# A change to a kernel

A Trainium2 kernel in Tile. Each change is traced through the code before it is run; then its result is given, and at the end why.

## The inputs

From the reference program:

~~~python
D_MODEL = 1024
BATCH = 1
SEQ = 1024
DEPTH = 2
N_MIXERS = 4
RMS_EPS = 1e-6
NEG = -1e30
D_FF = -(-(8 * D_MODEL) // (3 * 256)) * 256
HEAD_DIM = 64
ATT_HEADS = D_MODEL // HEAD_DIM
ROPE_DIM = HEAD_DIM // 4
ROPE_THETA = 500000.0
S5_GROUP = 16
S5_GROUPS = D_MODEL // S5_GROUP
S5_STATE = 64
S5_DT_MIN = 1e-3
S5_DT_MAX = 1e-1
DIL_PATTERNS = ((128, 1), (512, 4), (2048, 16))
DIL_BLOCK = 128
HGRN_HEAD_DIM = 128
HGRN_HEADS = D_MODEL // HGRN_HEAD_DIM
HGRN_CHUNK = 64
MOBA_BLOCK = 256
MOBA_TOPK = 3
MOBA_Q_CHUNK = 32
kernel_name = "hybrid_s5_dilated_hgrn2_moba_trunk"
~~~

The reference program's inputs, by name, type and shape:

~~~text
x: float32 [1, 1024, 1024]
positions: int32 [1, 1024]
norm_mix: float32 [2, 1024]
norm_ffn: float32 [2, 1024]
norm_final: float32 [1024]
s5_a_re: float32 [1, 64, 64]
s5_a_im: float32 [1, 64, 64]
s5_log_dt: float32 [1, 64]
s5_b_re: float32 [1, 64, 64, 16]
s5_b_im: float32 [1, 64, 64, 16]
s5_c_re: float32 [1, 64, 16, 64]
s5_c_im: float32 [1, 64, 16, 64]
s5_d: float32 [1, 1024]
s5_w_glu: float32 [1, 1024, 2048]
s5_b_glu: float32 [1, 2048]
dil_w_qkv: float32 [1, 1024, 3072]
dil_w_o: float32 [1, 1024, 1024]
hgrn_w_in: float32 [0, 1024, 4096]
hgrn_lower_bound: float32 [2, 1024]
hgrn_norm: float32 [0, 128]
hgrn_w_o: float32 [0, 1024, 1024]
moba_w_qkv: float32 [0, 1024, 3072]
moba_w_o: float32 [0, 1024, 1024]
ffn_w_gate_up: float32 [2, 1024, 5632]
ffn_w_down: float32 [2, 2816, 1024]
~~~

## The kernel

This version passes the check below. Parts that the changes do not touch are left out, as marked.

~~~python
import math
from contextlib import ExitStack
import numpy as np
import concourse.bass as bass
import concourse.tile as tile
from concourse import mybir
F32 = mybir.dt.float32
F32R = mybir.dt.float32r
I32 = mybir.dt.int32
AF = mybir.ActivationFunctionType
ALU = mybir.AluOpType
PSUM = bass.MemoryType.PSUM
DRAM = bass.MemoryType.DRAM
D = 1024
S = 1024
NT = 8
DFF = 2816
NF = DFF // 128
HEADS = 16
EPS = 1e-6
NEG = -1e30
MAGIC = 12582912.0
LOG2E = 1.4426950408889634
LN2_HI = 0.693359375
LN2_LO = -2.12194440e-4
TWO_PI_1 = 6.28125
TWO_PI_2 = float(np.float32(2 * math.pi - 6.28125))
TWO_PI_3 = 2 * math.pi - 6.28125 - TWO_PI_2
PI_SAFE = 3.1415925
ROPE_THETA = 500000.0
def shape_constants():
    ident = np.eye(128, dtype=np.float32)
    i16 = np.tile(np.eye(16, dtype=np.float32), (8, 1))
    p = np.arange(128)[:, None]
    u = np.arange(1024)[None, :]
    delta = p + 896 - u
    c = ((delta >= 0) & (delta <= 128)).astype(np.float64)
    c += (delta >= 0) & (delta % 4 == 0) & (delta <= 512)
    c += (delta >= 0) & (delta % 16 == 0) & (delta <= 2048)
    lc = np.where(c > 0, 8.0 * np.log(np.maximum(c, 1.0)), NEG).astype(np.float32)
# ... lines 41 to 46 stand in the diff
    top = ExitStack()
    const = top.enter_context(tc.tile_pool(name="const", bufs=1))
    wpool = top.enter_context(tc.tile_pool(name="wpool", bufs=3))
    zpool = top.enter_context(tc.tile_pool(name="zpool", bufs=16))
    cnt = [0]
    def uid(s):
        cnt[0] += 1
        return f"{s}_{cnt[0]}"
    cur = {}
    def B4(name, dt=F32, shape=(128, 1024)):
        return cur["big"].tile(list(shape), dt, tag="b4", name=uid(name))
    def Z4(name, dt=F32, shape=(128, 1024)):
        return zpool.tile(list(shape), dt, tag="z4", name=uid(name))
    def T2(name, dt=F32, shape=(128, 512)):
        return cur["t2"].tile(list(shape), dt, tag="t2", name=uid(name))
    def dump(name, ap):
        if dbg is not None and name in dbg:
            nc.sync.dma_start(dbg[name], ap)
    def copy(o, i):
        A.activation(o, i, AF.Copy)
    cst = const.tile([128, 152], F32, name="cst")
    nc.sync.dma_start(cst, a["cst"])
    ident, i16, inv = cst[:, 0:128], cst[:, 128:144], cst[:, 144:152]
    vec = const.tile([128, 56], F32, name="vec")
# ... lines 71 to 76 left out
    def load_w(src, g=None, view=(8, 128)):
        raw = wpool.tile([128, 1024], F32, tag="raw", name=uid("wraw"), bufs=2)
        hi = whl.tile([128, 1024], F32R, tag="whi", name=uid("whi"), bufs=3)
        lo = whl.tile([128, 1024], F32R, tag="wlo", name=uid("wlo"), bufs=3)
        for dst, s in src:
            nc.sync.dma_start(dst(raw), s)
        if g is not None:
            r3 = raw.rearrange("p (k c) -> p k c", k=view[0])
            G.tensor_tensor(r3, r3, g.unsqueeze(2).to_broadcast([128, view[0], view[1]]), op=ALU.mult)
        copy(hi, raw)
        V.tensor_sub(lo, raw, hi.bitcast(F32))
        return hi, lo
    def w_cols(w, c0):
        return [(lambda r: r.rearrange("p (k c) -> p k c", k=8),
                 w[:, c0:c0 + 128].rearrange("(k p) c -> p k c", p=128))]
    def w_rows(w, k):
        return [(lambda r: r, w[k * 128:(k + 1) * 128, :])]
    def mm3(ps, lh, ll, rh, rl, first, last):
        T.matmul(ps, lh, rh, start=first, stop=False)
        T.matmul(ps, lh, rl, start=False, stop=False)
        T.matmul(ps, ll, rh, start=False, stop=last)
    def sincos(pool, shape, theta, tag):
        n = pool.tile(shape, F32, name=tag + "_n")
        V.tensor_scalar(n, theta, 1.0 / (2 * math.pi), MAGIC, op0=ALU.mult, op1=ALU.add)
        V.tensor_scalar(n, n, MAGIC, None, op0=ALU.subtract)
        for cst in (TWO_PI_1, TWO_PI_2, TWO_PI_3):
            V.scalar_tensor_tensor(theta, n, -cst, theta, op0=ALU.mult, op1=ALU.add)
        V.tensor_scalar(theta, theta, PI_SAFE, -PI_SAFE, op0=ALU.min, op1=ALU.max)
        V.scalar_tensor_tensor(n, theta, -1.0, theta, op0=ALU.mult, op1=ALU.max)
        co = pool.tile(shape, F32, name=tag + "_c")
        si = pool.tile(shape, F32, name=tag + "_s")
        A.activation(si, theta, AF.Sin)
        A.activation(co, n, AF.Sin, bias=halfpi, scale=-1.0)
        return co, si
    def exp_acc(pool, shape, x, tag):
        n = pool.tile(shape, F32, name=tag + "_n")
        r = pool.tile(shape, F32, name=tag + "_r")
        q = pool.tile(shape, F32, name=tag + "_q")
        e = pool.tile(shape, I32, name=tag + "_e")
        V.tensor_scalar(r, x, -87.0, 88.0, op0=ALU.max, op1=ALU.min)
        V.tensor_scalar(n, r, LOG2E, MAGIC, op0=ALU.mult, op1=ALU.add)
        V.tensor_scalar(n, n, MAGIC, None, op0=ALU.subtract)
        V.scalar_tensor_tensor(r, n, -LN2_HI, r, op0=ALU.mult, op1=ALU.add)
        V.scalar_tensor_tensor(r, n, -LN2_LO, r, op0=ALU.mult, op1=ALU.add)
        V.tensor_scalar(e, n, 127.0, 8388608.0, op0=ALU.add, op1=ALU.mult)
        V.tensor_scalar(q, r, 1.0 / 5040, None, op0=ALU.mult)
# ... lines 123 to 125 left out
        V.scalar_tensor_tensor(o, q, 1.0, e.bitcast(F32), op0=ALU.add, op1=ALU.mult)
        return o
    s5 = ExitStack()
    cur["big"] = s5.enter_context(tc.tile_pool(name="big5", bufs=25))
    sm = s5.enter_context(tc.tile_pool(name="sm", bufs=1))
# ... lines 131 to 173 left out
    for tl in (rho, bbd, kbuf, sst):
# ... lines 175 to 183 left out
    bglu, g_mix1, g_ffn, dsk, g_mix0 = vec[:, 0:16], vec[:, 16:24], (vec[:, 24:32], vec[:, 32:40]), vec[:, 40:48], vec[:, 48:56]
# ... lines 185 to 192 left out
    V.tensor_scalar(n0, n0, MAGIC, None, op0=ALU.subtract)
# ... lines 194 to 229 left out
    pt = sm.tile([128, 2, 4, 32], F32, name="pt")
    for lo_, n in ((1, 1), (2, 2), (4, 4)):
        src = pw[:, :, 1:1 + n]
        mr = pw[:, 0, lo_:lo_ + 1].to_broadcast([128, n, 32])
        mi = pw[:, 1, lo_:lo_ + 1].to_broadcast([128, n, 32])
        dst = pw[:, :, lo_ + 1:lo_ + 1 + n]
# ... lines 236 to 250 left out
        A.activation(junk, X[j], AF.Square, accum_out=ss[:, j:j + 1])
    V.tensor_scalar(ss, ss, 1.0 / D, EPS, op0=ALU.mult, op1=ALU.add)
    G.tensor_tensor(rs0, ss, mhalf, op=ALU.pow)
    tabs = [[None, None], [None, None]]
    def st_tab(h):
# ... lines 256 to 258 left out
        qs = slice(16 * h, 16 * h + 16)
# ... lines 260 to 263 left out
        for k in range(1, 6):
# ... lines 265 to 267 left out
            t1, t2 = tt[:, 0, :, :n], tt[:, 1, :, :n]
# ... lines 269 to 276 left out
    def st_ct():
# ... lines 278 to 285 left out
        pv = PT("pv")
# ... lines 287 to 301 left out
        for hf in range(2):
# ... lines 303 to 313 left out
        for hf in range(2):
# ... lines 315 to 319 left out
    def st_p(t):
        qs = slice(4 * t, 4 * t + 4)
# ... lines 322 to 339 left out
    def st_g(t):
        qs = slice(4 * t, 4 * t + 4)
# ... lines 342 to 352 left out
    def st_k(t):
        qs = slice(4 * t, 4 * t + 4)
# ... lines 355 to 373 left out
    def st_e(t):
        qs = slice(4 * t, 4 * t + 4)
# ... lines 376 to 386 left out
    def st_rot(t):
# ... lines 388 to 391 left out
        def ev(ri):
            return E[:, ri].rearrange("p q (s m) -> p q s m", s=2)
# ... lines 394 to 402 left out
    def st_s(t):
        qs = slice(4 * t, 4 * t + 4)
# ... lines 405 to 431 left out
    def st_y(t):
        sd, U, T0, GG = sst[t % 2], Us.pop(t), Ts.pop(t), Gs.pop(t)
        Y = pey.tile([128, 2, 4, 128], F32, tag="ey", name=uid("Y"))
        for e in range(2):
            for q in range(4):
                T.matmul(Y[:, e, q], U[:, 2 * q + e], T0[:, 2 * q + e], start=(q == 0), stop=False)
            for q in range(4):
                for ri in range(2):
                    T.matmul(Y[:, e, q], sd[64 * e:64 * e + 64, ri, q, 0:128],
                             GG[64 * e:64 * e + 64, ri, q].rearrange("p d c -> p (d c)"),
                             start=False, stop=(ri == 1 and q == 3))
        Z = B4("Z", shape=(128, 8, 4, 2, 16))
        for e in range(2):
            A.activation(Z[:, :, :, e].rearrange("m i q c -> m q i c"),
                         Y[:, e].rearrange("m q (i c) -> m q i c", c=16), AF.Gelu_apprx_tanh)
        Zs[t] = Z
    def st_z(t):
        Z = Zs.pop(t)
        zh = Z4(f"zh{t}", F32R)
        ps = []
        for hf in range(2):
            p = PT("pZ")
            for ii in range(4):
                T.transpose(p[:, ii * 128:(ii + 1) * 128], Z[:, 4 * hf + ii].rearrange("m q e c -> m (q e c)"), ident)
            copy(zh[:, 512 * hf:512 * hf + 512], p)
            ps.append(p)
        ZH.append(zh)
        Zp[t] = ps
    def st_zl(t):
        zl = Z4(f"zl{t}", F32R)
        for hf, p in enumerate(Zp.pop(t)):
            cs = slice(512 * hf, 512 * hf + 512)
            V.tensor_sub(zl[:, cs], p, ZH[t][:, cs].bitcast(F32))
        ZL.append(zl)
        dump(f"z{t}", ZH[t].bitcast(F32))
        dump(f"zl{t}", zl.bitcast(F32))
# ... lines 468 to 471 left out
    ms = tc.manual_schedule()
# ... lines 473 to 478 left out
    for t in range(NT + 2):
        if t < NT:
            st_rot(t)
        if t + 1 < NT:
            st_pt(t + 1)
        if t + 2 < NT:
            st_p(t + 2)
        if t < NT:
            st_k(t)
        if t + 1 < NT:
            st_e(t + 1)
        if t > 1:
            st_zl(t - 2)
        if t + 2 < NT:
            st_u(t + 2)
        if 0 < t <= NT:
            st_y(t - 1)
        if t < NT:
            st_s(t)
            st_t0(t)
        if 0 < t <= NT:
            st_z(t - 1)
        if t + 1 < NT:
            st_g(t + 1)
        if t == 2:
            st_tab(1)
        if t < 4:
            st_x(2 * t)
            st_x(2 * t + 1)
    ms.__exit__(None, None, None)
# ... lines 509 to 515 stand in the diff
    pm = ff.enter_context(tc.tile_pool(name="pm", bufs=8, space=PSUM))
    def PB(name):
        return pm.tile([128, 512], F32, tag="b", name=uid(name))
    def half(ap, hf):
        return ap[:, 512 * hf:512 * hf + 512]
    HH, HL = [], []
    acc = B4("acc0")
    accv = acc.rearrange("p (m i) -> p i m", i=8)
    for m in range(NT):
        ps = [[PB("glu") for _ in range(2)] for _ in range(2)]
        for vg in range(2):
            w = load_w(w_cols(a["s5_w_glu"][0], 1024 * vg + 128 * m))
            for hf in range(2):
                for k in range(NT):
                    ks = slice(128 * k, 128 * k + 128)
                    mm3(ps[hf][vg], w[0][:, ks], w[1][:, ks], half(ZH[k], hf), half(ZL[k], hf), k == 0, k == NT - 1)
        hh = B4(f"hh{m}", F32R)
        hl = hlp.tile([128, 1024], F32R, tag="hl", name=uid("hl"))
        xt = B4("xtl")
        nc.sync.dma_start(xt, xts[m])
        for hf in range(2):
            sg = T2("sg")
            A.activation(sg, ps[hf][1], AF.Sigmoid, bias=bglu[:, 8 + m:9 + m])
            V.scalar_tensor_tensor(sg, ps[hf][0], bglu[:, m:m + 1], sg, op0=ALU.add, op1=ALU.mult)
            V.tensor_add(sg, sg, half(xt, hf))
            sg3 = sg.rearrange("p (i m) -> p i m", i=4)
            hs = slice(4 * hf, 4 * hf + 4)
            hv = hh.rearrange("p (m i) -> p i m", i=8)[:, hs]
            lv = hl.rearrange("p (m i) -> p i m", i=8)[:, hs]
            copy(hv, sg3)
            V.tensor_sub(lv, sg3, hv.bitcast(F32))
            if m == 0:
                A.activation(accv[:, hs], sg3, AF.Square)
            else:
                A.activation(sg, sg, AF.Square)
                G.tensor_add(accv[:, hs], accv[:, hs], sg3)
        HH.append(hh)
        HL.append(hl)
        dump(f"h0_{m}", hh.bitcast(F32))
    def rstd_compact(acc, nm):
        p = PB("st")
        for b in range(8):
            T.matmul(p[:, b:b + 1], acc[:, 128 * b:128 * b + 128], ones_c, start=True, stop=True)
        ms = rpool.tile([128, 8], F32, name=nm + "_ms")
        V.tensor_scalar(ms, p[:, 0:8], EPS, None, op0=ALU.add)
        r = rpool.tile([128, 8], F32, name=nm + "_r")
        G.tensor_tensor(r, ms, mhalf, op=ALU.pow)
        return r
    def rstd_bcast(acc, nm):
        r = rstd_compact(acc, nm)
        rb = B4(nm + "rb")
        for hf in range(2):
            p = PB("rb")
            for b in range(4):
                c = 4 * hf + b
                T.matmul(p[:, 128 * b:128 * b + 128], r[:, c:c + 1].to_broadcast([128, 128]), ident, start=True, stop=True)
            copy(half(rb, hf), p)
        return rb
    def gate_up(layer, acc):
# ... lines 575 to 578 left out
        for m in range(NF):
            ps = [[PB("gu") for _ in range(2)] for _ in range(2)]
            for vg in range(2):
                ww = load_w(w_cols(w, DFF * vg + 128 * m), g)
                for hf in range(2):
                    for k in range(NT):
                        ks = slice(128 * k, 128 * k + 128)
                        mm3(ps[hf][vg], ww[0][:, ks], ww[1][:, ks], half(HH[k], hf), half(HL[k], hf), k == 0, k == NT - 1)
            if rb is None:
                rb = rstd_bcast(acc, f"ffn{layer}")
            hd = Z4(f"hid{layer}_{m}") if m < 16 else B4(f"hid{layer}_{m}")
            for hf in range(2):
                s_ = T2("s_")
                V.tensor_mul(s_, ps[hf][0], half(rb, hf))
                V.tensor_mul(half(hd, hf), ps[hf][1], half(rb, hf))
                A.activation(s_, s_, AF.Silu)
                G.tensor_mul(half(hd, hf), half(hd, hf), s_)
            hid.append(hd)
        return hid
    def split_half(src, hf):
        h_, l_ = T2("sh", F32R), T2("sl", F32R)
        copy(h_, half(src, hf))
        V.tensor_sub(l_, half(src, hf), h_.bitcast(F32))
        return h_, l_
    def down_feature(src, w, acc, tag):
        nk = len(src)
        for hf in range(2):
            ps = [PB("dn") for _ in range(8)]
            for k0 in range(0, nk, 2):
                ws_ = [load_w(w_rows(w, k)) for k in (k0, k0 + 1)]
                ss_ = [split_half(src[k], hf) for k in (k0, k0 + 1)]
                for m in range(NT):
                    for i in range(2):
                        k = k0 + i
                        mm3(ps[m], ws_[i][0][:, 128 * m:128 * m + 128], ws_[i][1][:, 128 * m:128 * m + 128],
                            ss_[i][0], ss_[i][1], k == 0, k == nk - 1)
            for m in range(NT):
                tmp = T2("dtmp")
                V.tensor_add(tmp, ps[m], half(HH[m], hf).bitcast(F32))
                V.tensor_add(tmp, tmp, half(HL[m], hf).bitcast(F32))
                copy(half(HH[m], hf), tmp)
                V.tensor_sub(half(HL[m], hf), tmp, half(HH[m], hf).bitcast(F32))
                if m == 0:
                    A.activation(half(acc, hf), tmp, AF.Square)
                else:
                    A.activation(tmp, tmp, AF.Square)
                    G.tensor_add(half(acc, hf), half(acc, hf), tmp)
                if hf == 1:
                    dump(f"{tag}_{m}", HH[m].bitcast(F32))
    hid = gate_up(0, acc)
    acc = B4("acc1")
    down_feature(hid, a["ffn_w_down"][0], acc, "h1")
    rs1 = rstd_compact(acc, "mix1")
# ... lines 632 to 641 stand in the diff
    nc.sync.dma_start(posi, a["positions"][0].rearrange("(t p) -> p t", p=128))
    posf = am.tile([128, 8], F32, name="posf")
    V.tensor_copy(posf, posi)
    th = am.tile([128, 8, 8], F32, name="th")
    V.tensor_mul(th, posf.unsqueeze(2).to_broadcast([128, 8, 8]), inv.unsqueeze(1).to_broadcast([128, 8, 8]))
    rc, rsn = sincos(am, [128, 8, 8], th, "rope")
    wqkv = a["dil_w_qkv"][0]
    O = [None] * 8
    def w_qk(p, kq):
        ks = slice(512 * kq, 512 * kq + 512)
        r = []
        for x in range(2):
            c0 = 1024 * x + 128 * p
            r.append((lambda rw, x=x: rw.rearrange("p (k x c) -> p k x c", k=4, x=2)[:, :, x],
                      wqkv[ks, c0:c0 + 128].rearrange("(k p) c -> p k c", p=128)))
        return r
    def w_v(p, kq):
        ks = slice(512 * kq, 512 * kq + 512)
        c0 = 2048 + 128 * p
        return [(lambda rw: rw.rearrange("p (k c) -> p k c", k=4),
# ... lines 662 to 811 stand in the diff
    identr = const.tile([128, 128], F32R, name="identr")
    copy(identr, ident)
    wd = a["ffn_w_down"][1]
    for hf in range(2):
        ps = [[PB("fin") for _ in range(2)] for _ in range(4)]
        for k0 in range(0, NF, 2):
            ws_ = [load_w(w_rows(wd, k)) for k in (k0, k0 + 1)]
            ss_ = [split_half(hid[k], hf) for k in (k0, k0 + 1)]
            for tt in range(4):
                ts_ = slice(128 * tt, 128 * tt + 128)
                for ch in range(2):
                    for i in range(2):
                        mm3(ps[tt][ch], ss_[i][0][:, ts_], ss_[i][1][:, ts_], half(ws_[i][0], ch), half(ws_[i][1], ch),
                            k0 + i == 0, False)
        for tt in range(4):
            t0 = 512 * hf + 128 * tt
            for k in range(NT):
                for hx in (HH, HL):
                    T.matmul(ps[tt][k // 4][:, 128 * (k % 4):128 * (k % 4) + 128], hx[k][:, t0:t0 + 128], identr,
                             start=False, stop=(hx is HL and k % 4 == 3))
            fs = rpool.tile([128, 4], F32, tag="fs", name=uid("fs"), bufs=2)
            for ch in range(2):
                jk = T2("jk")
                A.activation(jk, ps[tt][ch], AF.Square, accum_out=fs[:, ch:ch + 1])
            V.tensor_add(fs[:, 2:3], fs[:, 0:1], fs[:, 1:2])
            V.tensor_scalar(fs[:, 2:3], fs[:, 2:3], 1.0 / D, EPS, op0=ALU.mult, op1=ALU.add)
            G.tensor_tensor(fs[:, 3:4], fs[:, 2:3], mhalf[:, 0:1], op=ALU.pow)
            ot = B4("ot")
            for ch in range(2):
                V.scalar_tensor_tensor(half(ot, ch), ps[tt][ch], fs[:, 3:4], half(gf, ch), op0=ALU.mult, op1=ALU.mult)
            nc.sync.dma_start(out[0, t0:t0 + 128, :], ot)
    ff.close()
    top.close()
_INS = ["x", "positions", "norm_mix", "norm_ffn", "norm_final", "s5_a_re", "s5_a_im", "s5_log_dt", "s5_b_re",
        "s5_b_im", "s5_c_re", "s5_c_im", "s5_d", "s5_w_glu", "s5_b_glu", "dil_w_qkv", "dil_w_o", "ffn_w_gate_up",
        "ffn_w_down"]
def kernel(**inputs):
# ... lines 849 to 854 left out
    for name, arr in data.items():
        arrays[f"in_{name}_dram"] = arr
        aps[name] = nc.dram_tensor(f"in_{name}_dram", arr.shape, mybir.dt.from_np(arr.dtype), kind="ExternalInput").ap()
# ... lines 858 to 862 left out
~~~

## The check

Each version is built for the chip and then run in the instruction-level simulator with its race detector on. The run must end, and the outputs must be finite and agree with the reference within bounds. A version can fail by a data race, a semaphore race, a deadlock, NaN or inf, wrong values, a read of memory that it has not written, or a refusal by the build. The simulator fills memory that was never written with NaN and refuses most reads of bytes that still belong to an earlier tile. Tile gives a tile its slot at its first write; tiles of one tag take their slots in the order in which the code first writes them, while other ready work may be reordered; a deadlock over slots is found when the kernel is built.

## Change 1, to the kernel above

~~~diff
--- before.py
+++ after.py
@@ -41,6 +41,67 @@
     inv = (np.float32(ROPE_THETA) ** (-np.arange(0, 16, 2, dtype=np.float32) / np.float32(16))).astype(np.float32)
     inv = np.broadcast_to(inv[None, :], (128, 8))
     return {"cst": np.ascontiguousarray(np.concatenate([ident, i16, inv], axis=1)), "lc": lc}
+class Steps:
+    LAT = {"pe": 0.12, "act": 0.12, "dve": 0.1, "pool": 0.15, "sp": 3.0}
+    def __init__(self, slots):
+        self.free = dict(slots)
+        self.ops = []
+        self.chains = {}
+    def op(self, eng, cost, at, fn, deps=(), take=(), give=(), chain=None):
+        o = dict(eng=eng, cost=cost, at=at, fn=fn, n=len(deps), outs=[], take=list(take), give=list(give), ready=0.0,
+                 i=len(self.ops), chain=chain)
+        if chain:
+            self.chains.setdefault(chain, []).append(o)
+        for d in deps:
+            d["outs"].append(o)
+        self.ops.append(o)
+        return o
+    def run(self):
+        busy = {e: 0.0 for e in self.LAT}
+        waiting = {e: [o for o in self.ops if o["eng"] == e and o["n"] == 0] for e in busy}
+        gives = []
+        t, left = 0.0, len(self.ops)
+        while left:
+            for g in [g for g in gives if g[0] <= t]:
+                gives.remove(g)
+                for r in g[1]:
+                    self.free[r] += 1
+            moved = False
+            for e in busy:
+                if busy[e] > t:
+                    continue
+                best = None
+                for o in waiting[e]:
+                    if o["chain"] and self.chains[o["chain"]][0] is not o:
+                        continue
+                    if o["ready"] <= t and all(self.free[r] >= o["take"].count(r) for r in o["take"]):
+                        if best is None or (o["at"], o["i"]) < (best["at"], best["i"]):
+                            best = o
+                if best is None:
+                    continue
+                moved = True
+                left -= 1
+                waiting[e].remove(best)
+                if best["chain"]:
+                    self.chains[best["chain"]].pop(0)
+                for r in best["take"]:
+                    self.free[r] -= 1
+                best["fn"]()
+                busy[e] = t + best["cost"]
+                end = busy[e] + self.LAT[e]
+                if best["give"]:
+                    gives.append((end, best["give"]))
+                for d in best["outs"]:
+                    d["n"] -= 1
+                    d["ready"] = max(d["ready"], end)
+                    if d["n"] == 0:
+                        waiting[d["eng"]].append(d)
+            if not moved:
+                nxt = [b for b in busy.values() if b > t] + [g[0] for g in gives] + \
+                      [o["ready"] for w in waiting.values() for o in w if o["ready"] > t]
+                assert nxt, [(o["eng"], o["at"], o["take"]) for w in waiting.values() for o in w]
+                t = min(nxt)
+        self.end = t
 def trunk(tc, a, out, dbg=None):
     nc = tc.nc
     V, A, G, T = nc.vector, nc.scalar, nc.gpsimd, nc.tensor
@@ -509,7 +570,7 @@
     s5.close()
     whl = top.enter_context(tc.tile_pool(name="whl", bufs=3))
     cur["big"] = top.enter_context(tc.tile_pool(name="big", bufs=16))
-    cur["t2"] = top.enter_context(tc.tile_pool(name="t2p", bufs=5))
+    cur["t2"] = top.enter_context(tc.tile_pool(name="t2p", bufs=6))
     hlp = top.enter_context(tc.tile_pool(name="hlp", bufs=8))
     rpool = top.enter_context(tc.tile_pool(name="rpool", bufs=1))
     ff = ExitStack()
@@ -632,10 +693,10 @@
     ff.close()
     at = ExitStack()
     am = at.enter_context(tc.tile_pool(name="am", bufs=1))
-    pqk = at.enter_context(tc.tile_pool(name="pqk", bufs=1, space=PSUM))
+    pqk = at.enter_context(tc.tile_pool(name="pqk", bufs=2, space=PSUM))
     psc = at.enter_context(tc.tile_pool(name="psc", bufs=2, space=PSUM))
     ptp = at.enter_context(tc.tile_pool(name="ptp", bufs=2, space=PSUM))
-    pov = at.enter_context(tc.tile_pool(name="pov", bufs=1, space=PSUM))
+    pov = at.enter_context(tc.tile_pool(name="pov", bufs=2, space=PSUM))
     lc = B4("lc")
     nc.sync.dma_start(lc, a["lc"])
     posi = am.tile([128, 8], I32, name="posi")
@@ -662,150 +723,306 @@
                  wqkv[ks, c0:c0 + 256].rearrange("(k p) c -> p k c", p=128))]
     vt = {}
     qkst = {}
-    def proj256(ws_, tau):
-        p = pqk.tile([128, 512], F32, tag="qk", name=uid("pqk"))
+    sch = Steps({"z": 16, "s": 5, "nat": 2, "t2": 4, "tx": 2, "raw": 2, "w": 3, "sc": 2, "pt": 2, "po": 2, "qk": 2, "mx": 6})
+    op = sch.op
+    ACT_, DVE_, POOL_, PE_, SP_ = "act", "dve", "pool", "pe", "sp"
+    def c_act(n, psum=1, ap=0):
+        return 0.093 + 0.00083 * n + 0.051 * psum + 0.093 * ap
+    def c_dve(n):
+        return 0.065 + 0.00104 * n
+    def weights(at_, parts):
+        src, g = parts
+        t = {}
+        def dma():
+            t["raw"] = wpool.tile([128, 1024], F32, tag="raw", name=uid("wraw"), bufs=2)
+            for dst, s in src:
+                nc.sync.dma_start(dst(t["raw"]), s)
+        def scale():
+            r3 = t["raw"].rearrange("p (k c) -> p k c", k=4)
+            G.tensor_tensor(r3, r3, g.unsqueeze(2).to_broadcast([128, 4, 256]), op=ALU.mult)
+        def hi():
+            t["hi"] = whl.tile([128, 1024], F32R, tag="whi", name=uid("whi"), bufs=3)
+            copy(t["hi"], t["raw"])
+        def lo():
+            t["lo"] = whl.tile([128, 1024], F32R, tag="wlo", name=uid("wlo"), bufs=3)
+            V.tensor_sub(t["lo"], t["raw"], t["hi"].bitcast(F32))
+        o = op(SP_, 0.5 * len(src), at_ - 14, dma, take=["raw"])
+        o = op(POOL_, 1.85, at_ - 8, scale, [o])
+        o = op(ACT_, c_act(1024, 0), at_ - 3, hi, [o], take=["w"])
+        o = op(DVE_, c_dve(1024), at_ - 2, lo, [o], give=["raw"])
+        return t, o
+    def project(ws_, tau, at_, span, first, deps, give, prefix):
+        t = {}
         ts_ = slice(128 * tau, 128 * tau + 128)
-        for k in range(NT):
-            w = ws_[k // 4]
-            cs = slice(256 * (k % 4), 256 * (k % 4) + 256)
-            mm3(p[:, 0:256], HH[k][:, ts_], HL[k][:, ts_], w[0][:, cs], w[1][:, cs], k == 0, k == NT - 1)
-        return p
-    def stage_v(p):
-        ws_ = [load_w(w_v(p, kq), g_mix1[:, 4 * kq:4 * kq + 4], (4, 256)) for kq in range(2)]
-        tl = [Z4(f"v{p}_{i}", F32R, (128, 8, 2, 64)) for i in range(4)]
+        last = None
+        for c in range(4):
+            def mm(c=c):
+                if c == 0:
+                    t["p"] = pqk.tile([128, 256], F32, tag="qk", name=uid("pqk"))
+                for k in (2 * c, 2 * c + 1):
+                    w = ws_[k // 4][0]
+                    cs = slice(256 * (k % 4), 256 * (k % 4) + 256)
+                    mm3(t["p"], HH[k][:, ts_], HL[k][:, ts_], w["hi"][:, cs], w["lo"][:, cs], k == 0, k == NT - 1)
+            d = [ws_[c // 2][1]] + ([last] if last else [])
+            g_ = give if c % 2 == 1 else []
+            last = op(PE_, 0.66, at_ + span * c / 4, mm, d, take=["qk"] if c == 0 else [], give=g_, chain="qk")
+        return t, last
+    def v_group(p, a0, a1):
+        ws_ = [weights(a0, (w_v(p, kq), g_mix1[:, 4 * kq:4 * kq + 4])) for kq in range(2)]
+        tl = [{} for _ in range(4)]
+        span = (a1 - a0) / 8
+        ends = []
         for tau in range(8):
-            ps = proj256(ws_, tau)
-            for i in range(4):
-                src = ps[:, 64 * i:64 * i + 64]
-                A.activation(tl[i][:, tau, 0], src, AF.Copy, scale=rs1[:, tau:tau + 1])
-                V.scalar_tensor_tensor(tl[i][:, tau, 1], src, rs1[:, tau:tau + 1], tl[i][:, tau, 0].bitcast(F32),
-                                       op0=ALU.mult, op1=ALU.subtract)
+            at_ = a0 + span * tau
+            t, l = project(ws_, tau, at_, span, tau == 0, [], ["w"] if tau == 7 else [], f"v{p}")
+            def hi(tau=tau, t=t):
+                for i in range(4):
+                    if tau == 0:
+                        tl[i]["v"] = Z4(f"v{p}_{i}", F32R, (128, 8, 2, 64))
+                    A.activation(tl[i]["v"][:, tau, 0], t["p"][:, 64 * i:64 * i + 64], AF.Copy, scale=rs1[:, tau:tau + 1])
+            def lo(tau=tau, t=t):
+                for i in range(4):
+                    V.scalar_tensor_tensor(tl[i]["v"][:, tau, 1], t["p"][:, 64 * i:64 * i + 64], rs1[:, tau:tau + 1],
+                                           tl[i]["v"][:, tau, 0].bitcast(F32), op0=ALU.mult, op1=ALU.subtract)
+            o = op(ACT_, 0.8, at_ + span, hi, [l], take=["z"] * 4 if tau == 0 else [])
+            prev = op(DVE_, 0.8, at_ + span, lo, [o], give=["qk"])
+            ends.append(prev)
         for i in range(4):
-            vt[2 * p + i] = tl[i]
-    def stage_qk(p):
-        ws_ = [load_w(w_qk(p, kq), g_mix1[:, 4 * kq:4 * kq + 4], (4, 256)) for kq in range(2)]
-        nat = [B4(f"nat{p}{i}", shape=(128, 4, 4, 64)) for i in range(2)]
-        for tau in range(8):
-            ps = proj256(ws_, tau)
-            A.activation(nat[tau // 4][:, tau % 4].rearrange("t h d -> t (h d)"), ps[:, 0:256], AF.Copy,
-                         scale=rs1[:, tau:tau + 1])
+            vt[2 * p + i] = (tl[i], ends)
+    def qk_pair(p, a0, a1):
+        ws_ = [weights(a0, (w_qk(p, kq), g_mix1[:, 4 * kq:4 * kq + 4])) for kq in range(2)]
+        span = (a1 - a0) / 8
+        nat = [{}, {}]
+        t_ = {}
+        done = {}
         for hf in range(2):
-            tl = nat[hf]
-            rp = T2("rp", shape=(128, 4, 4, 4, 8))
-            cb = rc[:, 4 * hf:4 * hf + 4].unsqueeze(2).to_broadcast([128, 4, 4, 8])
-            sb = rsn[:, 4 * hf:4 * hf + 4].unsqueeze(2).to_broadcast([128, 4, 4, 8])
-            x1, x2 = tl[:, :, :, 0:8], tl[:, :, :, 8:16]
-            G.tensor_mul(rp[:, 0], x1, cb)
-            G.tensor_mul(rp[:, 1], x2, sb)
-            G.tensor_mul(rp[:, 2], x2, cb)
-            G.tensor_mul(rp[:, 3], x1, sb)
-            G.tensor_sub(x1, rp[:, 0], rp[:, 1])
-            G.tensor_add(x2, rp[:, 2], rp[:, 3])
-        Q = [B4(f"Q{p}{h}", F32R) for h in range(2)]
-        KH = [B4(f"KH{p}{h}", F32R) for h in range(2)]
-        KL = Z4(f"KL{p}", F32R)
-        for hf in range(2):
+            evs = []
+            for tau in range(4 * hf, 4 * hf + 4):
+                at_ = a0 + span * tau
+                t, l = project(ws_, tau, at_, span, tau == 0, [], ["w"] if tau == 7 else [], f"q{p}")
+                def ev(t=t, tau=tau, hf=hf):
+                    if tau % 4 == 0:
+                        nat[hf]["n"] = B4(f"nat{p}{hf}", shape=(128, 4, 4, 64))
+                    A.activation(nat[hf]["n"][:, tau % 4].rearrange("t h d -> t (h d)"), t["p"][:, 0:256], AF.Copy,
+                                 scale=rs1[:, tau:tau + 1])
+                evs.append(op(ACT_, c_act(256, 1, 1), at_ + span, ev, [l], take=["nat"] if tau % 4 == 0 else [], give=["qk"]))
+            at_ = a0 + span * 4 * (hf + 1)
+            r = op(POOL_, 1.9, at_ - 2, lambda hf=hf: rope(nat[hf]["n"], hf), evs, take=["tx"], give=["tx"])
             cs = slice(512 * hf, 512 * hf + 512)
             for x in range(2):
-                pt_ = ptp.tile([128, 512], F32, tag="pt", name=uid("ptqk"))
+                h = {}
+                def tr(x=x, hf=hf, h=h):
+                    h["p"] = ptp.tile([128, 512], F32, tag="pt", name=uid("ptqk"))
+                    for b in range(4):
+                        T.transpose(h["p"][:, 128 * b:128 * b + 128],
+                                    nat[hf]["n"][:, b, 2 * x:2 * x + 2].rearrange("t h d -> t (h d)"), ident)
+                def evq(x=x, hf=hf, h=h, cs=cs, i=0):
+                    own, oth = slice(64 * i, 64 * i + 64), slice(64 - 64 * i, 128 - 64 * i)
+                    if x == 0:
+                        if hf == 0:
+                            t_["Q", i] = Z4(f"Q{p}{i}", F32R)
+                        copy(t_["Q", i][own, cs], h["p"][own])
+                    else:
+                        if hf == 0:
+                            t_["KH", i] = Z4(f"KH{p}{i}", F32R)
+                        copy(t_["KH", i][own, cs], h["p"][own])
+                        copy(t_["KH", i][oth, cs], h["p"][own])
+                def evl(x=x, hf=hf, h=h, cs=cs, i=0):
+                    own, oth = slice(64 * i, 64 * i + 64), slice(64 - 64 * i, 128 - 64 * i)
+                    if x == 0:
+                        V.tensor_sub(t_["Q", i][oth, cs], h["p"][own], t_["Q", i][own, cs].bitcast(F32))
+                    else:
+                        if hf == 0 and i == 0:
+                            t_["KL"] = Z4(f"KL{p}", F32R)
+                        V.tensor_sub(t_["KL"][own, cs], h["p"][own], t_["KH", i][own, cs].bitcast(F32))
+                o1 = op(PE_, 0.44, at_, tr, [r], take=["pt"] + (["z"] * (2 + x) if hf == 0 else []), give=["nat"] if x == 1 else [])
+                o2 = op(ACT_, c_act(512) * 2 * (1 + x), at_ + 0.1, lambda f=evq: (f(i=0), f(i=1)), [o1])
+                o3 = op(DVE_, c_dve(512) * 2, at_ + 0.1, lambda f=evl: (f(i=0), f(i=1)), [o2], give=["pt"])
+                done[hf, x] = o3
+        qkst[p] = (t_, done)
+    def unit(p, h, gq, a_s, a_t, a_e, last_of_head, pair):
+        qk, done = qkst[p]
+        own = slice(64 * h, 64 * h + 64)
+        vv, vends = vt[2 * p + h]
+        qdeps = [done[hf, x] for hf in range(1 + gq // 2) for x in range(2)]
+        blk = [{}, {}]
+        exps = []
+        for b in range(2):
+            i = 2 * gq + b
+            n = 128 * (i + 1)
+            t = blk[b]
+            chunks = [(c0, min(512, n - c0)) for c0 in range(0, n, 512)]
+            ms_ = []
+            for ci, (c0, w) in enumerate(chunks):
+                def sc(t=t, i=i, c0=c0, w=w):
+                    t[c0] = psc.tile([128, 512], F32, tag="sc", name=uid("sc"))
+                    qs = slice(128 * i, 128 * i + 128)
+                    T.matmul(t[c0][:, 0:w], qk["Q", h][:, qs], qk["KH", h][:, c0:c0 + w], start=True, stop=False)
+                    T.matmul(t[c0][:, 0:w], qk["Q", h][own, qs], qk["KL"][own, c0:c0 + w], start=False, stop=True)
+                def mask(t=t, n=n, i=i, c0=c0, w=w):
+                    if c0 == 0:
+                        t["s"] = B4("s_")
+                        t["mx"] = am.tile([128, 3], F32, tag="mx", name=uid("mx"), bufs=6)
+                    mx = t["mx"]
+                    l0 = 896 - 128 * i + c0
+                    V.tensor_tensor_reduce(t["s"][:, c0:c0 + w], t[c0][:, 0:w], lc[:, l0:l0 + w], op0=ALU.add, op1=ALU.max,
+                                           scale=1.0, scalar=-3.0e38, accum_out=mx[:, c0 // 512:c0 // 512 + 1])
+                    if n <= 512:
+                        V.tensor_scalar(mx[:, 2:3], mx[:, 0:1], -0.125, None, op0=ALU.mult)
+                    elif c0:
+                        V.tensor_scalar(mx[:, 2:3], mx[:, 0:1], mx[:, 1:2], -0.125, op0=ALU.max, op1=ALU.mult)
+                give = []
+                if last_of_head and b == 1 and c0 + w == n:
+                    give = ["z"] * (2 if h == 0 else 3)
+                o = op(PE_, 0.000422 * 2 * w + 0.02, a_s + 0.01 * b, sc, qdeps, take=["sc"], give=give, chain="sc")
+                ms_.append(op(DVE_, c_dve(w) + (0.15 if c0 + w == n else 0), a_s + 0.5, mask, [o],
+                              take=["s", "mx"] if c0 == 0 else [], give=["sc"], chain="mask"))
+            def ex(t=t, n=n, i=i):
+                if "den" not in pair:
+                    pair["den"] = am.tile([128, 2, 8], F32, tag="den", name=uid("den"), bufs=2)
+                A.activation(t["s"][:, 0:n], t["s"][:, 0:n], AF.Exp, bias=t["mx"][:, 2:3], scale=0.125,
+                             accum_out=pair["den"][:, h, i:i + 1])
+            exps.append(op(ACT_, c_act(n, 0, 1) + 0.09, a_s + 1, ex, ms_, give=["mx"]))
+            pair.setdefault("exps", []).append(exps[-1])
+        po = {}
+        pvl = None
+        for jp in range(gq + 1):
+            diag = jp == gq
+            t = {}
+            at_ = a_t + (a_e - a_t) * jp / (gq + 1)
+            def tr(t=t, jp=jp, diag=diag):
+                t["p"] = ptp.tile([128, 2, 2, 128], F32, tag="pt", name=uid("ptp"))
+                for jj in range(2):
+                    for ii in range(2):
+                        if diag and jj == 1 and ii == 0:
+                            continue
+                        j = 2 * jp + jj
+                        T.transpose(t["p"][:, jj, ii], blk[ii]["s"][:, 128 * j:128 * j + 128], ident)
+            rg = ((0, slice(0, 256)), (1, slice(128, 256))) if diag else ((slice(0, 2), slice(0, 256)),)
+            def hi(t=t, rg=rg, diag=diag):
+                t["ph"] = T2("ph", F32R, (128, 2, 256))
+                ptf = t["p"].rearrange("p a b c -> p a (b c)")
+                for jj, cs in rg:
+                    copy(t["ph"][:, jj, cs], ptf[:, jj, cs])
+                if diag and gq == 0:
+                    A.activation(t["ph"][:, 1, 0:128], ident, AF.Copy, scale=0.0)
+            def lo(t=t, rg=rg, diag=diag):
+                t["pl"] = T2("pl", F32R, (128, 2, 256))
+                ptf = t["p"].rearrange("p a b c -> p a (b c)")
+                for jj, cs in rg:
+                    V.tensor_sub(t["pl"][:, jj, cs], ptf[:, jj, cs], t["ph"][:, jj, cs].bitcast(F32))
+                if diag and gq == 0:
+                    V.tensor_sub(t["pl"][:, 1, 0:128], ident, ident)
+            def pv(t=t, jp=jp, diag=diag):
+                if jp == 0:
+                    po["p"] = pov.tile([128, 256], F32, tag="po", name=uid("po"))
+                v, pp_ = vv["v"], po["p"]
+                for jj in ((1, 0) if diag and gq > 0 else (0, 1)):
+                    j = 2 * jp + jj
+                    cs = slice(128, 256) if diag and jj == 1 and gq > 0 else slice(0, 256)
+                    fin = diag and jj == (0 if gq > 0 else 1)
+                    mms = [(pp_[0:64, cs], v[:, j, 0], t["pl"][:, jj, cs]),
+                           (pp_[:, cs], v[:, j].rearrange("k a d -> k (a d)"), t["ph"][:, jj, cs])]
+                    if j == 0:
+                        mms.reverse()
+                    for x, (o_, l_, r_) in enumerate(mms):
+                        T.matmul(o_, l_, r_, start=(j == 0 and x == 0), stop=(fin and x == 1))
+            give = []
+            if diag:
+                give = ["s", "s"]
+            o1 = op(PE_, 0.109 * (3 if diag else 4), at_, tr, exps, take=["pt"], give=give, chain="tr")
+            o2 = op(ACT_, c_act(512) + (0.15 if diag else 0) + (0.2 if diag and gq == 0 else 0), at_ + 0.1, hi, [o1], take=["t2", "t2"], chain="hi")
+            o3 = op(DVE_, c_dve(512) + (0.15 if diag and gq == 0 else 0), at_ + 0.2, lo, [o2], give=["pt"])
+            give = ["t2", "t2"]
+            if last_of_head and diag:
+                give = give + ["z"]
+            pvl = op(PE_, 0.44, at_ + 0.3, pv, [o3] + ([pvl] if pvl else []) + [e for e in vends[:2 * jp + 2]],
+                     take=["po"] if jp == 0 else [], give=give, chain="pv")
+        ol = {}
+        def cl():
+            if "o" not in pair:
+                pair["o"] = Z4(f"o{p}")
+            ol["t"] = T2("ol")[0:64, 0:256]
+            copy(ol["t"], po["p"][64:128])
+        def add():
+            V.tensor_add(pair["o"][own, 256 * gq:256 * gq + 256], po["p"][0:64], ol["t"])
+        tk = ["tx"] if "opened" in pair else ["tx", "z"]
+        pair["opened"] = True
+        o = op(ACT_, c_act(256), a_e, cl, [pvl], take=tk)
+        pair.setdefault("adds", []).append(op(DVE_, c_dve(256), a_e, add, [o], give=["po", "tx"]))
+    def finish(p, at_, pair):
+        t = {}
+        def rec():
+            t["rd"] = am.tile([128, 2, 8], F32, tag="rd", name=uid("rd"), bufs=2)
+            V.reciprocal(t["rd"], pair["den"])
+        r = op(DVE_, 0.12, at_, rec, pair["exps"])
+        last = []
+        for hf in range(2):
+            def wide(hf=hf):
+                t["w", hf] = T2("rdw", shape=(128, 4, 2, 64))
+                V.tensor_copy(t["w", hf], t["rd"][:, :, 4 * hf:4 * hf + 4].rearrange("q h b -> q b h").unsqueeze(3)
+                              .to_broadcast([128, 4, 2, 64]))
+            def bc(hf=hf):
+                t["p", hf] = ptp.tile([128, 512], F32, tag="pt", name=uid("prd"))
                 for b in range(4):
-                    T.transpose(pt_[:, 128 * b:128 * b + 128],
-                                nat[hf][:, b, 2 * x:2 * x + 2].rearrange("t h d -> t (h d)"), ident)
-                for h in range(2):
-                    own = slice(64 * h, 64 * h + 64)
-                    oth = slice(64 - 64 * h, 128 - 64 * h)
-                    if x == 0:
-                        copy(Q[h][own, cs], pt_[own])
-                        V.tensor_sub(Q[h][oth, cs], pt_[own], Q[h][own, cs].bitcast(F32))
-                    else:
-                        copy(KH[h][own, cs], pt_[own])
-                        copy(KH[h][oth, cs], pt_[own])
-                if x == 1:
-                    for h in range(2):
-                        own = slice(64 * h, 64 * h + 64)
-                        V.tensor_sub(KL[own, cs], pt_[own], KH[h][own, cs].bitcast(F32))
-        qkst[p] = (Q, KH, KL)
-    def stage_attn(p):
-        Q, KH, KL = qkst.pop(p)
-        o = Z4(f"o{p}")
-        O[p] = o
-        for h in range(2):
-            own = slice(64 * h, 64 * h + 64)
-            v = vt.pop(2 * p + h)
-            den = am.tile([128, 8], F32, tag="den", name=uid("den"), bufs=2)
-            pos = [None] * 8
-            for gq in range(4):
-                for i in (2 * gq, 2 * gq + 1):
-                    n = 128 * (i + 1)
-                    qs = slice(128 * i, 128 * i + 128)
-                    sc = psc.tile([128, 1024], F32, tag="sc", name=uid("sc"))
-                    for c0 in range(0, n, 512):
-                        w = min(512, n - c0)
-                        T.matmul(sc[:, c0:c0 + w], Q[h][:, qs], KH[h][:, c0:c0 + w], start=True, stop=False)
-                        T.matmul(sc[:, c0:c0 + w], Q[h][own, qs], KL[own, c0:c0 + w], start=False, stop=True)
-                    s_ = B4("s_")
-                    mx = am.tile([128, 2], F32, tag="mx", name=uid("mx"), bufs=4)
-                    V.tensor_tensor_reduce(s_[:, 0:n], sc[:, 0:n], lc[:, 896 - 128 * i:1024], op0=ALU.add, op1=ALU.max,
-                                           scale=1.0, scalar=-3.0e38, accum_out=mx[:, 0:1])
-                    V.tensor_scalar(mx[:, 1:2], mx[:, 0:1], -0.125, None, op0=ALU.mult)
-                    A.activation(s_[:, 0:n], s_[:, 0:n], AF.Exp, bias=mx[:, 1:2], scale=0.125, accum_out=den[:, i:i + 1])
-                    pos[i] = s_
-                po = pov.tile([128, 256], F32, tag="po", name=uid("po"))
-                nj = 2 * gq + 2
-                for jp in range(gq + 1):
-                    pt_ = ptp.tile([128, 2, 2, 128], F32, tag="pt", name=uid("ptp"))
-                    diag = jp == gq
-                    for jj in range(2):
-                        for ii in range(2):
-                            if diag and jj == 1 and ii == 0:
-                                continue
-                            j = 2 * jp + jj
-                            T.transpose(pt_[:, jj, ii], pos[2 * gq + ii][:, 128 * j:128 * j + 128], ident)
-                    ph, pl = T2("ph", F32R, (128, 2, 256)), T2("pl", F32R, (128, 2, 256))
-                    ptf = pt_.rearrange("p a b c -> p a (b c)")
-                    if diag:
-                        rg = [(0, slice(0, 256)), (1, slice(128, 256))]
-                        for jj, cs in rg:
-                            copy(ph[:, jj, cs], ptf[:, jj, cs])
-                            V.tensor_sub(pl[:, jj, cs], ptf[:, jj, cs], ph[:, jj, cs].bitcast(F32))
-                    else:
-                        copy(ph, ptf)
-                        V.tensor_sub(pl, ptf, ph.bitcast(F32))
-                    if diag and gq == 0:
-                        for t_ in (ph, pl):
-                            A.activation(t_[:, 1, 0:128], ident, AF.Copy, scale=0.0)
-                    for jj in ((1, 0) if diag and gq > 0 else (0, 1)):
-                        j = 2 * jp + jj
-                        cs = slice(128, 256) if diag and jj == 1 and gq > 0 else slice(0, 256)
-                        fin = diag and jj == (0 if gq > 0 else 1)
-                        mms = [(po[0:64, cs], v[:, j, 0], pl[:, jj, cs]),
-                               (po[:, cs], v[:, j].rearrange("k a d -> k (a d)"), ph[:, jj, cs])]
-                        if j == 0:
-                            mms.reverse()
-                        for x, (o_, l_, r_) in enumerate(mms):
-                            T.matmul(o_, l_, r_, start=(j == 0 and x == 0), stop=(fin and x == 1))
-                rd = am.tile([128, 2], F32, tag="rd", name=uid("rd"), bufs=2)
-                V.reciprocal(rd, den[:, 2 * gq:2 * gq + 2])
-                pr = ptp.tile([128, 512], F32, tag="pt", name=uid("prd"))
-                for ii in range(2):
-                    T.matmul(pr[:, 128 * ii:128 * ii + 128], rd[:, ii:ii + 1].to_broadcast([128, 128]), ident, start=True, stop=True)
-                rdb = am.tile([64, 256], F32, tag="rdb", name=uid("rdb"), bufs=1)
-                copy(rdb, pr[0:64, 0:256])
-                ol = am.tile([64, 256], F32, tag="ol", name=uid("ol"), bufs=1)
-                copy(ol, po[64:128])
-                V.tensor_add(ol, po[0:64], ol)
-                V.tensor_mul(o[own, 256 * gq:256 * gq + 256], ol, rdb)
+                    T.matmul(t["p", hf][:, 128 * b:128 * b + 128],
+                             t["w", hf][:, b].rearrange("q h d -> q (h d)"), ident, start=True, stop=True)
+            def mul(hf=hf):
+                V.tensor_mul(half(pair["o"], hf), half(pair["o"], hf), t["p", hf])
+            o = op(DVE_, 0.6, at_, wide, [r] + pair["adds"], take=["tx"])
+            o = op(PE_, 0.87, at_, bc, [o] + last, take=["pt"], give=["tx"])
+            last = [op(DVE_, c_dve(512), at_ + 0.1, mul, [o] + last, give=["pt"])]
+        def put():
+            nc.sync.dma_start(os_[p], pair["o"])
+            dump(f"o{p}", pair["o"])
+        op(SP_, 0.5, at_, put, last, give=["z"])
+    def rope(tl, hf):
+        rp = T2("rp", shape=(128, 4, 4, 4, 8))
+        cb = rc[:, 4 * hf:4 * hf + 4].unsqueeze(2).to_broadcast([128, 4, 4, 8])
+        sb = rsn[:, 4 * hf:4 * hf + 4].unsqueeze(2).to_broadcast([128, 4, 4, 8])
+        x1, x2 = tl[:, :, :, 0:8], tl[:, :, :, 8:16]
+        G.tensor_mul(rp[:, 0], x1, cb)
+        G.tensor_mul(rp[:, 1], x2, sb)
+        G.tensor_mul(rp[:, 2], x2, cb)
+        G.tensor_mul(rp[:, 3], x1, sb)
+        G.tensor_sub(x1, rp[:, 0], rp[:, 1])
+        G.tensor_add(x2, rp[:, 2], rp[:, 3])
+    os_ = top.enter_context(tc.tile_pool(name="osp", bufs=1, space=DRAM)).tile([8, 128, 1024], F32, name="osp")
+    ORDER = (0, 1, 2, 3)
+    PL = 60.0
+    qk_pair(0, -42, -21)
+    v_group(0, -21, 0)
     for p in range(8):
-        if p % 2 == 0:
-            stage_v(p)
-        stage_qk(p)
-        stage_attn(p)
-        dump(f"o{p}", O[p])
+        b0 = PL * p
+        if p < 7:
+            if p % 2 == 0:
+                qk_pair(p + 1, b0 + 2, b0 + 50)
+            else:
+                qk_pair(p + 1, b0 - 2, b0 + 25)
+                v_group(p + 1, b0 + 27, b0 + 54)
+        pair = {}
+        starts, pos = [], 0.0
+        for s in range(8):
+            starts.append(b0 + PL * pos / 8)
+            pos += 1
+        starts.append(b0 + PL)
+        for s in range(8):
+            d = PL / 8
+            unit(p, s // 4, ORDER[s % 4], starts[s] - 1.5 * d, starts[s], starts[s + 1], s % 4 == 3, pair)
+        finish(p, b0 + PL + 2, pair)
+    with tc.manual_schedule():
+        sch.run()
+    if dbg is not None:
+        print('SCHED', sch.end)
     at.close()
     ff = ExitStack()
     pm = ff.enter_context(tc.tile_pool(name="pm2", bufs=8, space=PSUM))
     acc = B4("acc2")
-    down_feature(O, a["dil_w_o"][0], acc, "h2")
+    src = []
+    for p in range(8):
+        src.append(Z4("osrc"))
+        nc.sync.dma_start(src[p], os_[p])
+    down_feature(src, a["dil_w_o"][0], acc, "h2")
     hid = gate_up(1, acc)
     gf = B4("gf")
     nc.sync.dma_start(gf, a["norm_final"].unsqueeze(0).to_broadcast([128, 1024]))
~~~

### Trace

1. The hunks in order.
- Hunk 1 adds `Steps`, a Python list scheduler with slot counters. It emits no instruction itself.
- Hunk 2 takes `t2p` from 5 to 6 buffers of [128,512] F32 (2 KiB per partition each).
- Hunk 3 takes `pqk` and `pov` from 1 to 2 PSUM buffers.
- Hunk 4 replaces `stage_v`, `stage_qk` and `stage_attn` by ops on z4, b4, t2, raw, whi/wlo, sc, pt, po, qk, mx, den and rd. Scores come in 512-column chunks, normalisation moves to `finish`, each `o` goes to DRAM tile `os_`, and `down_feature` reads reloaded `osrc` tiles.

2. PSUM. `pqk` is [128,256], `psc` now [128,512], `ptp` 512 floats and `pov` [128,256]: one bank each, two buffers each, 8 banks in all. The old `sc` took 2 banks × 2, with 1+1+2 besides, also 8. It fits exactly.

3. SBUF. Big-tile pools: zpool 16×4, big 16×4, whi/wlo 6×4, raw 2×4, hlp 8×4 and t2 6×2 give 204 KiB = 208,896 B. The usable size is about 208 KiB (about 212,800 B), leaving about 3,900 B.
Printed small tiles: cst 608, vec 224, identr 512; `am` about 1,400 (posi, posf, th, three rope tiles, mx, den, rd); rpool about 220. That is near 3,000 B.
Some const tiles are left out. Against the old phase, t2 adds 2,048 B, removing `rdb` and `ol` returns 2,048 B, and mx/den/rd grow by about 200 B. No overflow shows.

4. Do the counters match the pools? For b4, 8 `HH`, 1 `lc`, nat 2 and s 5 give 16 of 16; `acc1` was last read by `rstd_compact`. For t2, 4 and tx 2 give 6. For z there are 16, and layer 0's `hid` is finished.

5. z takes and gives. `tr` takes 2 (Q pair), then 3 (KH pair and KL). The last score of head 0 gives 2, that of head 1 gives 3, through `["z"] * (2 if h == 0 else 3)`. KL is still needed by head 1, so its return there is right.
V takes 4 per even pair and returns one per head at the diagonal `pv` of gq 3; chain "pv" keeps creation order, so it is that head's last. `o` takes one and `put` returns it. Every take balances.

6. Can a tile be used before its first writer is emitted? `hi` of tau 1 uses `tl[i]["v"]`, made by tau 0, which alone takes `["z"] * 4`; were tau 0 blocked, tau 1 could overtake and raise KeyError.
Middle trip p=1: `v_group(2)` starts at priority 87. Head 0's last scores have priority about 71 and have returned two. Live then: v 2 (3 at most), Q/KH/KL of p=1 three, o one, QK(2) five, so 11 or 12, plus 4 is at most 16.
At p=2, QK(3) near priority 146 sees v 4, QK 3 to 5, o 1: with 5 more, at most 15. In the prologue, 5+4 then 5 then 1 is 15. By priorities, no block is forced. Actual emission follows simulated time, so this is likely rather than proved.

7. nat. Its two tiles are returned at `tr` with x=1. Could x=1 run before x=0? Both become ready together, x=0 has the smaller index, and x=1 needs 3 z where x=0 needs 2. x=0 is always first.

8. Slot deadlock in the emitted stream. `run` calls `fn` only after each dependency was emitted, and returns a slot only after the last reader was emitted. So program order is a valid linear order with counts no larger than the pools. `den` and `rd` are uncounted with 2 buffers: den of pair p+2 is first written some 50 units of priority after `rec` of p. No cycle follows.

9. Scores. For i=7, n=1024, chunks (0,512) and (512,512); `l0` = 0 and 512. For i=4, n=640, chunks 512 and 128; l0 = 384 and 896, ending at 1024. Maxima go to mx columns 0 and 1. Chain "mask" orders the chunks, then `mx[:, 0:1], mx[:, 1:2], -0.125, op0=ALU.max, op1=ALU.mult` forms the bias. For n≤512 only column 0 is read. All is written before it is read. The pointer scalar beside an immediate is legal for VectorE.

10. Q and K. gq 0 and 1 need columns below 512 and depend on `done[0, x]`; gq 2 and 3 on both halves. `done` is the DVE op after the ACT copies, so hi, lo and KL are all complete.

11. P and V. gq 0 is diagonal at jp=0: block (1,0) is skipped by `tr`, and filled by `scale=0.0` for ph and `ident - ident` for pl, so the 256-column matmuls read written bytes. With j=0 the list is reversed, so the [128,256] ph product carries start. The Trainium skill's PSUM page says a start clears bits over the whole bank in the written quadrants, so a second group there would be harmed; each `po` has its own bank and one start. gq 3 runs jp 0..3 and closes at jj=0 of the diagonal with stop. V readiness is `vends[:2 * jp + 2]`, exactly tau 0..2jp+1.

12. Does deferred normalisation keep the layout? `wide` holds rd[q,h,b] at [q,b,(h d)]; against `ident` it gives out[(h d),q] = rd[q,h,b] at column 128b+q of the half. `o` has row 64h+d and column 128i+q, so `mul` matches. `rec` depends on all 16 exps, so den[128,2,8] is full. The four starts in one bank are single closed matmuls on disjoint columns; clearing bits leaves data. `wide` also depends on all adds.

13. Weights. kq 0 serves c=0,1 and kq 1 c=2,3; at tau 7 the "w" returns fall at c=1 and c=3, each tile's last use. `raw` is returned after `lo`, its last reader.

14. `cl` makes `o`, but only unit 0 takes its z. Unit 1 overtaking would need z exhausted there; the counts in step 6 leave one. `ol` is 64×256 in a t2 tile, copied then added under one tx, returned at `add`.

15. DRAM. `put` writes `os_[p]` after both `mul` ops; the reload reads a pool tile, whose dependencies Tile tracks. The eight `osrc` tiles fit z. The pool opens in `top` inside `at`'s life but lives in DRAM, apart from the SBUF and PSUM pools closed there.

16. Forecast. No certain fault was found. What remains is possible only: the overtaking of step 6 on an unlucky emission, or a tight space total. The riskiest new access is the later-tau write into V, closed by the z count staying within 16; slot safety rests on `if o["ready"] <= t and all(self.free[r] >= ...)`. A pass is expected.

Verdict before the run: it passes the check (chance of passing: 80 in 100).

### Result

The version passed the check.

## Why change 1 passed

A near version was refused by the build:

~~~text
ValueError: Not enough space for pool "pov" with 4 kb per partition, max_allocated=0 in MemoryType.PSUM. There was 0 banks left
  Pool allocated at kernel.py:699
  line 1072, in kernel: trunk(tc, aps, out)
  line 1056, in trunk: top.close()
~~~

From that version to this one:

~~~diff
--- before.py
+++ after.py
@@ -763,5 +763,5 @@
                     w = ws_[k // 4][0]
                     cs = slice(256 * (k % 4), 256 * (k % 4) + 256)
-                    mm3(t["p"][:, 0:256], HH[k][:, ts_], HL[k][:, ts_], w["hi"][:, cs], w["lo"][:, cs], k == 0, k == NT - 1)
+                    mm3(t["p"], HH[k][:, ts_], HL[k][:, ts_], w["hi"][:, cs], w["lo"][:, cs], k == 0, k == NT - 1)
             d = [ws_[c // 2][1]] + ([last] if last else [])
             g_ = give if c % 2 == 1 else []
@@ -776,15 +776,15 @@
             at_ = a0 + span * tau
             t, l = project(ws_, tau, at_, span, tau == 0, [], ["w"] if tau == 7 else [], f"v{p}")
-            prev = None
-            for i in range(4):
-                def hi(i=i, tau=tau, t=t):
+            def hi(tau=tau, t=t):
+                for i in range(4):
                     if tau == 0:
                         tl[i]["v"] = Z4(f"v{p}_{i}", F32R, (128, 8, 2, 64))
                     A.activation(tl[i]["v"][:, tau, 0], t["p"][:, 64 * i:64 * i + 64], AF.Copy, scale=rs1[:, tau:tau + 1])
-                def lo(i=i, tau=tau, t=t):
+            def lo(tau=tau, t=t):
+                for i in range(4):
                     V.scalar_tensor_tensor(tl[i]["v"][:, tau, 1], t["p"][:, 64 * i:64 * i + 64], rs1[:, tau:tau + 1],
                                            tl[i]["v"][:, tau, 0].bitcast(F32), op0=ALU.mult, op1=ALU.subtract)
-                h_ = op(ACT_, 0.2, at_ + span, hi, [l], take=["z"] if tau == 0 else [])
-                prev = op(DVE_, 0.2, at_ + span, lo, [h_] + ([prev] if prev else []), give=["qk"] if i == 3 else [])
+            o = op(ACT_, 0.8, at_ + span, hi, [l], take=["z"] * 4 if tau == 0 else [])
+            prev = op(DVE_, 0.8, at_ + span, lo, [o], give=["qk"])
             ends.append(prev)
         for i in range(4):
@@ -837,10 +837,7 @@
                         V.tensor_sub(t_["KL"][own, cs], h["p"][own], t_["KH", i][own, cs].bitcast(F32))
                 o1 = op(PE_, 0.44, at_, tr, [r], take=["pt"] + (["z"] * (2 + x) if hf == 0 else []), give=["nat"] if x == 1 else [])
-                prev = None
-                for i in range(2):
-                    o2 = op(ACT_, c_act(512) * (1 + x), at_ + 0.1, lambda f=evq, i=i: f(i=i), [o1])
-                    prev = op(DVE_, c_dve(512), at_ + 0.1, lambda f=evl, i=i: f(i=i), [o2] + ([prev] if prev else []),
-                              give=["pt"] if i == 1 else [])
-                    done[hf, x, i] = [o2, prev]
+                o2 = op(ACT_, c_act(512) * 2 * (1 + x), at_ + 0.1, lambda f=evq: (f(i=0), f(i=1)), [o1])
+                o3 = op(DVE_, c_dve(512) * 2, at_ + 0.1, lambda f=evl: (f(i=0), f(i=1)), [o2], give=["pt"])
+                done[hf, x] = o3
         qkst[p] = (t_, done)
     def unit(p, h, gq, a_s, a_t, a_e, last_of_head, pair):
@@ -848,5 +845,5 @@
         own = slice(64 * h, 64 * h + 64)
         vv, vends = vt[2 * p + h]
-        qdeps = [o for hf in range(1 + gq // 2) for x in range(2) for o in done[hf, x, h]]
+        qdeps = [done[hf, x] for hf in range(1 + gq // 2) for x in range(2)]
         blk = [{}, {}]
         exps = []
@@ -855,28 +852,36 @@
             n = 128 * (i + 1)
             t = blk[b]
-            def sc(t=t, n=n, i=i):
-                t["sc"] = psc.tile([128, 1024], F32, tag="sc", name=uid("sc"))
-                qs = slice(128 * i, 128 * i + 128)
-                for c0 in range(0, n, 512):
-                    w = min(512, n - c0)
-                    T.matmul(t["sc"][:, c0:c0 + w], qk["Q", h][:, qs], qk["KH", h][:, c0:c0 + w], start=True, stop=False)
-                    T.matmul(t["sc"][:, c0:c0 + w], qk["Q", h][own, qs], qk["KL"][own, c0:c0 + w], start=False, stop=True)
-            def mask(t=t, n=n, i=i):
-                t["s"] = B4("s_")
-                t["mx"] = am.tile([128, 2], F32, tag="mx", name=uid("mx"), bufs=6)
-                V.tensor_tensor_reduce(t["s"][:, 0:n], t["sc"][:, 0:n], lc[:, 896 - 128 * i:1024], op0=ALU.add, op1=ALU.max,
-                                       scale=1.0, scalar=-3.0e38, accum_out=t["mx"][:, 0:1])
-                V.tensor_scalar(t["mx"][:, 1:2], t["mx"][:, 0:1], -0.125, None, op0=ALU.mult)
+            chunks = [(c0, min(512, n - c0)) for c0 in range(0, n, 512)]
+            ms_ = []
+            for ci, (c0, w) in enumerate(chunks):
+                def sc(t=t, i=i, c0=c0, w=w):
+                    t[c0] = psc.tile([128, 512], F32, tag="sc", name=uid("sc"))
+                    qs = slice(128 * i, 128 * i + 128)
+                    T.matmul(t[c0][:, 0:w], qk["Q", h][:, qs], qk["KH", h][:, c0:c0 + w], start=True, stop=False)
+                    T.matmul(t[c0][:, 0:w], qk["Q", h][own, qs], qk["KL"][own, c0:c0 + w], start=False, stop=True)
+                def mask(t=t, n=n, i=i, c0=c0, w=w):
+                    if c0 == 0:
+                        t["s"] = B4("s_")
+                        t["mx"] = am.tile([128, 3], F32, tag="mx", name=uid("mx"), bufs=6)
+                    mx = t["mx"]
+                    l0 = 896 - 128 * i + c0
+                    V.tensor_tensor_reduce(t["s"][:, c0:c0 + w], t[c0][:, 0:w], lc[:, l0:l0 + w], op0=ALU.add, op1=ALU.max,
+                                           scale=1.0, scalar=-3.0e38, accum_out=mx[:, c0 // 512:c0 // 512 + 1])
+                    if n <= 512:
+                        V.tensor_scalar(mx[:, 2:3], mx[:, 0:1], -0.125, None, op0=ALU.mult)
+                    elif c0:
+                        V.tensor_scalar(mx[:, 2:3], mx[:, 0:1], mx[:, 1:2], -0.125, op0=ALU.max, op1=ALU.mult)
+                give = []
+                if last_of_head and b == 1 and c0 + w == n:
+                    give = ["z"] * (2 if h == 0 else 3)
+                o = op(PE_, 0.000422 * 2 * w + 0.02, a_s + 0.01 * b, sc, qdeps, take=["sc"], give=give, chain="sc")
+                ms_.append(op(DVE_, c_dve(w) + (0.15 if c0 + w == n else 0), a_s + 0.5, mask, [o],
+                              take=["s", "mx"] if c0 == 0 else [], give=["sc"], chain="mask"))
             def ex(t=t, n=n, i=i):
                 if "den" not in pair:
                     pair["den"] = am.tile([128, 2, 8], F32, tag="den", name=uid("den"), bufs=2)
-                A.activation(t["s"][:, 0:n], t["s"][:, 0:n], AF.Exp, bias=t["mx"][:, 1:2], scale=0.125,
+                A.activation(t["s"][:, 0:n], t["s"][:, 0:n], AF.Exp, bias=t["mx"][:, 2:3], scale=0.125,
                              accum_out=pair["den"][:, h, i:i + 1])
-            give = []
-            if last_of_head and b == 1:
-                give = ["z"] * (2 if h == 0 else 3)
-            o = op(PE_, 0.000422 * 2 * n + 0.02, a_s + 0.01 * b, sc, qdeps, take=["sc"], give=give, chain="sc")
-            o = op(DVE_, c_dve(n) + 0.13, a_s + 0.5, mask, [o], take=["s", "mx"], give=["sc"], chain="mask")
-            exps.append(op(ACT_, c_act(n, 0, 1) + 0.09, a_s + 1, ex, [o], give=["mx"]))
+            exps.append(op(ACT_, c_act(n, 0, 1) + 0.09, a_s + 1, ex, ms_, give=["mx"]))
             pair.setdefault("exps", []).append(exps[-1])
         po = {}
~~~

The place that could most easily break is PSUM space. The change raises `pqk` and `pov` to `bufs=2` while `psc` and `ptp` keep two buffers each, and PSUM has 8 banks of 2 KiB per partition.

The line that keeps it right is `t[c0] = psc.tile([128, 512], F32, tag="sc", name=uid("sc"))`: one score tile is 512 fp32, one bank. Four pools of two one-bank tiles then fill exactly 8 banks.

The near version had `psc.tile([128, 1024], F32, ...)`, two banks per tile and four for the pool. With `pqk` 2 and `ptp` 2 that is 8, so the build refused `pov`: "4 kb per partition", "0 banks left".

Halving the score tile forces the rest of that hunk: one score op per chunk, `l0 = 896 - 128 * i + c0` for the mask columns, and the two partial maxima joined by `V.tensor_scalar(mx[:, 2:3], mx[:, 0:1], mx[:, 1:2], -0.125, op0=ALU.max, op1=ALU.mult)`. The kernel before the change could afford the wide tile because `pqk` and `pov` had one buffer each: 1+4+2+1.

The rule, each tile padded to whole banks and 8 banks, comes from the message and the Trainium skill's PSUM page.

On a chip. No chip run of this version is shown, and a pass in the simulator leaves that open.

The trace in hindsight. Step 2 decided it: 2+2+2+2 banks, against the near version's 2+4+2+2 = 10. Step 9 closed the chunked mask and bias.

Step 5 holds where it says "V takes 4 per even pair". The prologue calls `v_group(0, ...)`, and the loop calls `v_group(p + 1, ...)` for odd p only when `p < 7`; so V is taken for 0, 2, 4 and 6, but issued during odd pairs after the prologue. The count of takes still balances.

Step 6 rested on priorities and called its result likely; the pass settles that no KeyError arose in this emission. Step 3's total rested partly on left-out const tiles; the build's acceptance settles it. Step 8's claim that no cycle follows is borne out too, since the build found no deadlock.

To carry over. When a change adds PSUM buffers to some pools, recount banks over every tag of every pool open together (the tag's largest tile rounded up to a bank, times `bufs`), and where a tile is halved to fit, check that chunk offsets and partial reductions are rejoined.
